# A change to a kernel

A Trainium2 kernel in Tile for eight cores. Each change is traced through the code before it is run; then its result is given, and at the end why.

## The inputs

From the reference program:

~~~python
D_MODEL = 1024
BATCH = 1
SEQ = 256
DEPTH = 2
N_MIXERS = 2
MOBA_HEADS = 16
MOBA_HEAD_DIM = D_MODEL // MOBA_HEADS
MOBA_BLOCK = 256
MOBA_TOPK = 3
MOBA_QCHUNK = 128
GMLP_EXPAND = 6
GMLP_DV = GMLP_EXPAND * D_MODEL // 2
GMLP_GROUPS = 8
GMLP_GROUP_DIM = GMLP_DV // GMLP_GROUPS
GMLP_CHUNK = 128
MOE_GROUPS = 8
MOE_EXPERTS_PER_GROUP = 8
MOE_EXPERTS = MOE_GROUPS * MOE_EXPERTS_PER_GROUP
MOE_TOPK = 2
MOE_D_EXPERT = D_MODEL // 4
MOE_ROW_BLOCK = 128
LN_EPS = 1e-5
DEEPNORM_ALPHA = (2.0 * DEPTH) ** 0.25
DEEPNORM_BETA = (8.0 * DEPTH) ** -0.25
N_MOBA_LAYERS = (DEPTH + 1) // 2
N_GMLP_LAYERS = DEPTH // 2
kernel_name = "hybrid_moba_gmlp_hmoe_deepnorm"
_drawn_inputs = setup_float32
def setup_float32(seed: int = 0) -> dict:
    key = jax.random.key(0)
    ks = jax.random.split(key, 24)
    D, E, F = D_MODEL, MOE_EXPERTS, MOE_D_EXPERT
    nrm = lambda k, shape, s: jax.random.normal(k, shape, jnp.float32) * s
    return {
        "x": nrm(ks[0], (BATCH, SEQ, D), 1.0),
        "moba_w_qkv": nrm(ks[1], (N_MOBA_LAYERS, D, 3 * D), D ** -0.5),
        "moba_w_o": nrm(ks[2], (N_MOBA_LAYERS, D, D), D ** -0.5 * DEEPNORM_BETA),
        "gmlp_w_in": nrm(ks[3], (N_GMLP_LAYERS, D, 2 * GMLP_DV), D ** -0.5),
        "gmlp_b_in": nrm(ks[4], (N_GMLP_LAYERS, 2 * GMLP_DV), 0.02),
        "gmlp_ln_g": 1.0 + nrm(ks[5], (N_GMLP_LAYERS, GMLP_DV), 0.02),
        "gmlp_ln_b": nrm(ks[6], (N_GMLP_LAYERS, GMLP_DV), 0.02),
        "gmlp_w_s": nrm(ks[7], (N_GMLP_LAYERS, GMLP_GROUPS, GMLP_CHUNK, GMLP_CHUNK), GMLP_CHUNK ** -0.5),
        "gmlp_b_s": 1.0 + nrm(ks[8], (N_GMLP_LAYERS, GMLP_GROUPS, GMLP_CHUNK), 0.02),
        "gmlp_w_out": nrm(ks[9], (N_GMLP_LAYERS, GMLP_DV, D), GMLP_DV ** -0.5 * DEEPNORM_BETA),
        "ln1_g": 1.0 + nrm(ks[10], (DEPTH, D), 0.02),
        "ln1_b": nrm(ks[11], (DEPTH, D), 0.02),
        "ln2_g": 1.0 + nrm(ks[12], (DEPTH, D), 0.02),
        "ln2_b": nrm(ks[13], (DEPTH, D), 0.02),
        "moe_w_grp": nrm(ks[14], (DEPTH, D, MOE_GROUPS), D ** -0.5),
        "moe_b_grp": nrm(ks[15], (DEPTH, MOE_GROUPS), 0.01),
        "moe_w_rt": nrm(ks[16], (DEPTH, D, E), D ** -0.5),
        "moe_b_rt": nrm(ks[17], (DEPTH, E), 0.01),
        "moe_w1": nrm(ks[18], (DEPTH, E, D, F), D ** -0.5),
        "moe_w3": nrm(ks[19], (DEPTH, E, D, F), D ** -0.5),
        "moe_w2": nrm(ks[20], (DEPTH, E, F, D), F ** -0.5 * DEEPNORM_BETA),
    }
def setup_float32(seed=0):
    import zlib
    import numpy as np
    out = dict(_drawn_inputs(seed))
    spreads = {}
    factors = {'gmlp_b_in': 7.782,
     'gmlp_ln_g': 38.866,
     'gmlp_ln_b': 37.2,
     'gmlp_b_s': 28.008,
     'moe_b_grp': 27.353,
     'moe_b_rt': 23.525}
    for name, (base, spread) in spreads.items():
        noise = np.random.default_rng([zlib.crc32(name.encode()), seed]).standard_normal(out[name].shape)
        drawn = base * np.exp(spread * noise) if base else spread * noise
        out[name] = __import__('jax').numpy.asarray(drawn.astype(out[name].dtype))
    for name, factor in factors.items():
        out[name] = (out[name] * factor).astype(out[name].dtype)
    return out
def setup_inputs():
    return {k: jnp.asarray(v).astype(jnp.bfloat16) for k, v in setup_float32(0).items()}
~~~

## The kernel

This version passes the check below.

~~~python
import numpy as np
import ml_dtypes
import concourse.bass as bass
from concourse import mybir
from contextlib import ExitStack, nullcontext
BF = mybir.dt.bfloat16
F32 = mybir.dt.float32
AF = mybir.ActivationFunctionType
OP = mybir.AluOpType
AX = mybir.AxisListType
P = 128
D = 1024
CE = 32
KOUT = 4
G8 = [list(range(8))]
ALPHA = float((2.0 * 2) ** 0.25)
EPS = 1e-5
AHI = float(np.float32(ALPHA).astype(ml_dtypes.bfloat16))
ALO = ALPHA - AHI
CORES = ("core_a", "core_b", "hbm")
def input_shard_spec():
    return {
        "moba_w_o": (None, CORES, None),
        "gmlp_ln_g": (None, CORES),
        "gmlp_ln_b": (None, CORES),
        "gmlp_w_s": (None, CORES, None, None),
        "gmlp_b_s": (None, CORES, None),
        "gmlp_w_out": (None, CORES, None),
        "moe_w1": (None, CORES, None, None),
        "moe_w3": (None, CORES, None, None),
        "moe_w2": (None, CORES, None, None),
    }
def kernel(tc, ins, outs):
    nc = tc.nc
    out = outs[0]
    MM = nc.tensor.matmul
    V = nc.vector
    A = nc.scalar
    i = np.arange(P)
    eye = (i[:, None] == i[None, :]).astype(np.float32)
    upper = (i[:, None] < i[None, :]).astype(np.float32)
    mask = np.where(i[None, :] <= i[:, None], 0.0, -1e30).astype(np.float32)
    tri = (i[None, :] <= i[:, None]).astype(np.float32)
    ones = np.ones((P, P), np.float32)
    qsel = np.zeros((P, P), np.float32)
    for q in range(4):
        qsel[q, (i // 16) % 4 == q] = 1.0
    cb_np = np.concatenate([eye, mask, upper, tri, ones, -512.0 * eye, qsel, AHI * eye, ALO * eye], axis=1).astype(ml_dtypes.bfloat16)
    blk = ((i[:, None] % 16 == i[None, :] % 16) & (i[:, None] // 64 == i[None, :] // 64)).astype(np.float32) / 1024.0
    iota = np.broadcast_to(np.arange(CE, dtype=np.float32)[None, :] - 512.0, (P, CE))
    extra = np.broadcast_to(np.array([0.0, 256.0 * EPS, -0.5, -0.5] + [CE * m + 0.5 for m in range(1, 8)], np.float32)[None, :], (P, 11))
    cf_np = np.concatenate([blk, iota, extra], axis=1).astype(np.float32)
    cb_d = nc.inline_tensor(cb_np, name="cb_const")
    cf_d = nc.inline_tensor(cf_np, name="cf_const")
    pid = nc.sync.partition_id()
    pid_g = nc.gpsimd.partition_id()
    with ExitStack() as ctx:
        cp = ctx.enter_context(tc.sbuf_pool(name="const", bufs=1))
        wp = ctx.enter_context(tc.sbuf_pool(name="wexp", bufs=11))
        sp = ctx.enter_context(tc.sbuf_pool(name="work", bufs=1))
        rp = ctx.enter_context(tc.sbuf_pool(name="rot", bufs=2))
        pp = ctx.enter_context(tc.psum_pool(name="psA", bufs=4))
        py = ctx.enter_context(tc.psum_pool(name="psY", bufs=1))
        ps = ctx.enter_context(tc.psum_pool(name="psS", bufs=2))
        def bank(dt=F32, n=512):
            return pp.tile([P, n if dt == F32 else 1024], dt, name="bk", tag="A")
        def small(dt=F32):
            return ps.tile([P, 512 if dt == F32 else 1024], dt, name="sm", tag="S")
        wtile = cp.tile([P, 256], BF, name="wtile")
        V.memset(wtile[:], 0.5)
        def pe_fill(src, n):
            d = py.tile([P, 1024], F32, name="pewarm", tag="Y")
            for _ in range(n):
                MM(d[:, 0:256], lhsT=wtile[:, 0:128], rhs=src, start=True, stop=True)
        pe_fill(wtile[:], 18)
        xn = sp.tile([P, 2, 1024], BF, name="xn", tag="xn")
        for h in range(2):
            nc.sync.dma_start(out=xn[:, h, :], in_=ins["x"][0, h * 128:(h + 1) * 128, :])
        cb = cp.tile([P, 9 * P], BF, name="cb")
        nc.scalar.dma_start(out=cb[:, 0:256], in_=cb_d[:, 0:256])
        cf = cp.tile([P, P + CE + 11], F32, name="cf")
        ident = cb[:, 0:128]
        upper_c = cb[:, 256:384]
        mask_c = cb[:, 128:256]
        tri_c = cb[:, 384:512]
        ones_c = cb[:, 512:640]
        m512_c = cb[:, 640:768]
        qsel_c = cb[:, 768:896]
        ahi_c = cb[:, 896:1024]
        alo_c = cb[:, 1024:1152]
        blk_c = cf[:, 0:128]
        iota_c = cf[:, P:P + CE]
        epsv_c = cf[:, P + CE:P + CE + 2]
        half_c = cf[:, P + CE + 2:P + CE + 4]
        lims_c = cf[:, P + CE + 4:P + CE + 11]
        wst = wp.tile([P, 6144], BF, name="wst", tag="w")
        wq = wst[:, 0:3072].rearrange("p (k s c) -> p k s c", k=8, s=3)
        wo = wst[:, 3072:4096]
        for s in range(3):
            src = ins["moba_w_qkv"][0].rearrange("(k p) c -> p k c", p=P)
            nc.sync.dma_start(out=wq[:, :, s, :], in_=src[:, :, bass.ds(pid * 128 + s * 1024, 128)])
        nc.sync.dma_start(out=wo, in_=ins["moba_w_o"][0])
        xo = sp.tile([P, 256], BF, name="xo")
        for q in range(4):
            for h in range(2):
                src = ins["x"][0, h * 128:(h + 1) * 128, q * 256:(q + 1) * 256]
                nc.gpsimd.dma_start(out=xo[h * 64 + q * 16:h * 64 + q * 16 + 16, :], in_=src[bass.ds(pid_g * 16, 16), :])
        nc.gpsimd.dma_start(out=cb[:, 256:1152], in_=cb_d[:, 256:1152])
        nc.gpsimd.dma_start(out=cf[:], in_=cf_d[:, :])
        bin_row = cp.tile([1, 384], BF, name="bin_row")
        bu_row = cp.tile([1, 384], BF, name="bu_row")
        lgb = cp.tile([1, 384], BF, name="lgb")
        brow = cp.tile([1, 384], BF, name="brow")
        bsr = cp.tile([1, 128], BF, name="bsr")
        wsn = cp.tile([P, 128], BF, name="wsn")
        prm = cp.tile([4, 8, 256], BF, name="prm")
        for j, nm in enumerate(["ln1_g", "ln1_b", "ln2_g", "ln2_b"]):
            nc.gpsimd.dma_start(out=prm[:, 2 * j:2 * j + 2, :], in_=ins[nm].rearrange("l (q f) -> q l f", q=4))
        wg = cp.tile([P, 2, 4, 16], BF, name="wg")
        wr = cp.tile([P, 2, 4, 128], BF, name="wr")
        br = cp.tile([1, 2, 72], BF, name="br")
        for l in range(2):
            nc.gpsimd.dma_start(out=wg[:, l], in_=ins["moe_w_grp"][l].rearrange("(q j f) c -> j q (f c)", q=4, f=2))
            nc.gpsimd.dma_start(out=wr[:, l], in_=ins["moe_w_rt"][l].rearrange("(q j f) c -> j q (f c)", q=4, f=2))
        nc.gpsimd.dma_start(out=br[:, :, 0:8], in_=ins["moe_b_grp"][:, :].unsqueeze(0))
        nc.gpsimd.dma_start(out=br[:, :, 8:72], in_=ins["moe_b_rt"][:, :].unsqueeze(0))
        wdmas = []
        def wdma(dst, src):
            d = nc.sync.dma_start(out=dst, in_=src)
            if len(wdmas) >= KOUT:
                tc.add_manual_dep(d.ins, wdmas[-KOUT].ins.name, mybir.DependencyInfo(mybir.DependencyClass.Sync, mybir.DependencyReason.DATA), reason="weight queue depth")
            wdmas.append(d)
        def load_experts(l, es):
            ws = [wp.tile([P, 3, 2048], BF, name="wexp", tag="w") for e in es]
            for js in ((0, 1), (2,)):
                for w, e in zip(ws, es):
                    for j in js:
                        src = ins[("moe_w1", "moe_w3", "moe_w2")[j]][l, e].rearrange("(p k) f -> p (k f)", p=P)
                        for c in range(2):
                            wdma(w[:, j, c * 1024:(c + 1) * 1024], src[:, c * 1024:(c + 1) * 1024])
            return ws
        w_l0 = load_experts(0, range(4)) + load_experts(0, range(4, 8))
        win = wp.tile([P, 8, 768], BF, name="win", tag="w")
        wsrc = ins["gmlp_w_in"][0].rearrange("(k p) c -> p k c", p=P)
        for j, o in ((1, 3072), (0, 0)):
            for k4 in range(0, 8, 4):
                wdma(win[:, k4:k4 + 4, j * 384:(j + 1) * 384], wsrc[:, k4:k4 + 4, bass.ds(pid * 384 + o, 384)])
        wou = wp.tile([P, 6144], BF, name="wou", tag="w")
        wout = wou[:, 0:3072].rearrange("p (k c) -> p k c", k=3)
        for k in range(3):
            wdma(wout[:, k, :], ins["gmlp_w_out"][0].rearrange("(k p) c -> p k c", p=P)[:, k, :])
        w_l1 = load_experts(1, [0])
        def exch(dst, src, **kw):
            with tc.collective(replica_groups=G8, shared_outs=[dst], sems=1) as cc:
                inc = cc.remote_dma_broadcast_einops(dst, src, remote_sem=cc.sems[0], **kw)
                cc.wait_inc(cc.sems[0], inc, acquire=[dst])
        def reduce_scatter(part, nm, xres, after=None):
            rs = sp.tile([P, 8, 256], BF, name="rs_" + nm, tag="rs", bufs=1)
            acc = small()
            with (tc.issue_after(after.ins) if after is not None else nullcontext()):
                MM(acc[:, 0:256], lhsT=ahi_c, rhs=xres[:], start=True, stop=False)
                MM(acc[:, 0:256], lhsT=alo_c, rhs=xres[:], start=False, stop=False)
            exch(rs[:], part[:].rearrange("p h d -> p (h d)"), rearrange="R (S t) (g f) -> S (g t) R f", sizes=dict(g=8, t=16))
            for r in range(8):
                last = MM(acc[:, 0:256], lhsT=ident, rhs=rs[:, r, :], start=False, stop=(r == 7))
            return acc, last
        def layer_norm(acc, g, b, nm):
            st = sp.tile([P, 2], F32, name="st_" + nm, tag="st", bufs=2)
            V.tensor_reduce(out=st[:, 0:1], in_=acc[0][:, 0:256], axis=AX.X, op=OP.add)
            junk = sp.tile([P, 256], F32, name="junk_" + nm, tag="junk", bufs=1)
            A.activation(out=junk[:], in_=acc[0][:, 0:256], func=AF.Square, accum_out=st[:, 1:2])
            s = small()
            with tc.issue_after(acc[1].ins):
                MM(s[:, 0:2], lhsT=blk_c, rhs=epsv_c, start=True, stop=False)
            MM(s[:, 0:2], lhsT=blk_c, rhs=st[:], start=False, stop=True)
            mv = sp.tile([P, 4], F32, name="mv_" + nm, tag="mv", bufs=2)
            V.tensor_copy(mv[:, 0:1], s[:, 0:1])
            V.scalar_tensor_tensor(out=mv[:, 2:3], in0=mv[:, 0:1], scalar=mv[:, 0:1], in1=s[:, 1:2], op0=OP.mult, op1=OP.subtract, reverse1=True)
            nc.gpsimd.tensor_tensor(out=mv[:, 3:4], in0=mv[:, 2:3], in1=half_c[:, 0:1], op=OP.pow)
            t = sp.tile([P, 256], F32, name="lt_" + nm, tag="lt", bufs=1)
            V.scalar_tensor_tensor(out=t[:], in0=acc[0][:, 0:256], scalar=mv[:, 0:1], in1=g, op0=OP.subtract, op1=OP.mult)
            y = sp.tile([P, 256], BF, name="y_" + nm, tag="y_" + nm)
            V.scalar_tensor_tensor(out=y[:], in0=t[:], scalar=mv[:, 3:4], in1=b, op0=OP.mult, op1=OP.add)
            return y
        def own_T(y, nm, pair=False):
            pt = small(BF)
            for fh in range(2):
                nc.tensor.transpose(pt[:, fh * 128:(fh + 1) * 128], y[:].rearrange("p (j f) -> p f j", f=2)[:, fh] if pair else y[:, fh * 128:(fh + 1) * 128], ident)
            yT = sp.tile([P, 2, 4, 2, 16], BF, name="yT_" + nm)
            for fh in range(2):
                V.tensor_copy(yT[:, fh], pt[:, fh * 128:(fh + 1) * 128].rearrange("p (h q t) -> p q h t", h=2, q=4))
            yT = yT[:].rearrange("p a q h t -> p a (q h t)")
            return yT
        def warm(func, src):
            d = rp.tile([1, 1], F32, name="warm", tag="warm")
            A.activation(out=d[:], in_=src, func=func)
        def evac_part(part, h, c, src, k):
            (V.tensor_copy if k % 2 == 0 else A.copy)(part[:, h, c * 512:(c + 1) * 512], src)
        xT = sp.tile([P, 8, 256], BF, name="xT", tag="xT")
        for g in range(4):
            b = bank(BF)
            for kk in range(2):
                k = g * 2 + kk
                for h in range(2):
                    nc.tensor.transpose(b[:, (kk * 2 + h) * 128:(kk * 2 + h + 1) * 128], xn[:, h, k * 128:(k + 1) * 128], ident)
            (V.tensor_copy if g % 2 == 0 else A.copy)(xT[:, 2 * g:2 * g + 2, :], b[:, 0:512].rearrange("p (k n) -> p k n", k=2))
        qk = sp.tile([P, 2, 256], BF, name="qk")
        b = bank()
        for s in range(2):
            for k in range(8):
                MM(b[:, s * 256:(s + 1) * 256], lhsT=wq[:, k, s, :], rhs=xT[:, k, :], start=(k == 0), stop=(k == 7))
        V.tensor_copy(qk[:], b[:].rearrange("p (s n) -> p s n", s=2))
        vv = sp.tile([P, 2, 128], BF, name="vv")
        b = bank()
        for h in range(2):
            for k in range(8):
                MM(b[:, h * 128:(h + 1) * 128], lhsT=xT[:, k, h * 128:(h + 1) * 128], rhs=wq[:, k, 2, :], start=(k == 0), stop=(k == 7))
        A.copy(vv[:], b[:, 0:256].rearrange("p (s n) -> p s n", s=2))
        sc = []
        mx = sp.tile([P, 4], F32, name="mx")
        sums = sp.tile([P, 4], F32, name="sums")
        for a in range(2):
            b = bank()
            sl = slice(a * 64, a * 64 + 64)
            MM(b[:, 0:128], lhsT=qk[sl, 0, 0:128], rhs=qk[sl, 1, 0:128], start=True, stop=False)
            MM(b[:, 0:128], lhsT=ident, rhs=mask_c, start=False, stop=True)
            MM(b[:, 128:384], lhsT=qk[sl, 0, 128:256], rhs=qk[sl, 1, 0:256], start=True, stop=False)
            MM(b[:, 256:384], lhsT=ident, rhs=mask_c, start=False, stop=True)
            V.tensor_reduce(out=mx[:, 2 * a:2 * a + 1], in_=b[:, 0:128], axis=AX.X, op=OP.max)
            V.tensor_reduce(out=mx[:, 2 * a + 1:2 * a + 2], in_=b[:, 128:384], axis=AX.X, op=OP.max)
            sc.append(b)
        nmx = sp.tile([P, 4], F32, name="nmx")
        V.tensor_scalar(out=nmx[:], in0=mx[:], scalar1=-0.125, scalar2=None, op0=OP.mult)
        pm = sp.tile([P, 2, 384], BF, name="pm", tag="um")
        for a in range(2):
            for qi, cs in enumerate([slice(0, 128), slice(128, 384)]):
                c = 2 * a + qi
                A.activation(out=pm[:, a, cs], in_=sc[a][:, cs], func=AF.Exp, bias=nmx[:, c:c + 1], scale=0.125, accum_out=sums[:, c:c + 1])
        rin = sp.tile([P, 4], F32, name="rin")
        V.reciprocal(rin[:], sums[:])
        pTs = sp.tile([P, 2, 384], BF, name="pTs", tag="guT")
        for a in range(2):
            for qi, cs in enumerate([slice(0, 128), slice(128, 384)]):
                c = 2 * a + qi
                V.tensor_scalar(out=pm[:, a, cs], in0=pm[:, a, cs], scalar1=rin[:, c:c + 1], scalar2=None, op0=OP.mult)
            b = bank(BF)
            for j in range(3):
                nc.tensor.transpose(b[:, j * 128:(j + 1) * 128], pm[:, a, j * 128:(j + 1) * 128], ident)
            (V.tensor_copy if a == 0 else A.copy)(pTs[:, a, :], b[:, 0:384])
        ob = bank()
        for a in range(2):
            vs = slice(a * 64, a * 64 + 64)
            MM(ob[vs, 0:128], lhsT=vv[:, 0, vs], rhs=pTs[:, a, 0:128], start=True, stop=True)
            MM(ob[vs, 128:256], lhsT=vv[:, 0, vs], rhs=pTs[:, a, 128:256], start=True, stop=False)
            MM(ob[vs, 128:256], lhsT=vv[:, 1, vs], rhs=pTs[:, a, 256:384], start=False, stop=True)
        oT = sp.tile([P, 256], BF, name="oT")
        V.tensor_copy(oT[:], ob[:, 0:256])
        part = sp.tile([P, 2, 1024], BF, name="part0", tag="part", bufs=1)
        for h in range(2):
            for c in range(2):
                b = bank()
                pl = MM(b[:], lhsT=oT[:, h * 128:(h + 1) * 128], rhs=wo[:, c * 512:(c + 1) * 512], start=True, stop=True)
                evac_part(part, h, c, b[:], h * 2 + c)
        lnp = cp.tile([P, 8, 256], BF, name="lnp")
        for j in range(4):
            b = bank()
            with tc.issue_after(pl.ins):
                MM(b[:], lhsT=qsel_c[0:4, :], rhs=prm[:, 2 * j:2 * j + 2, :], start=True, stop=True)
            A.copy(lnp[:, 2 * j:2 * j + 2, :], b[:].rearrange("p (a f) -> p a f", a=2))
        acc = reduce_scatter(part, "a0", xo, pl)
        x1 = layer_norm(acc, lnp[:, 0, :], lnp[:, 2, :], "l0a")
        def gmlp_params():
            nc.gpsimd.dma_start(out=bin_row[:], in_=ins["gmlp_b_in"][:, bass.ds(pid_g * 384 + 3072, 384)])
            nc.gpsimd.dma_start(out=bu_row[:], in_=ins["gmlp_b_in"][:, bass.ds(pid_g * 384, 384)])
            nc.gpsimd.dma_start(out=lgb[:], in_=ins["gmlp_ln_g"][:, :])
            nc.gpsimd.dma_start(out=brow[:], in_=ins["gmlp_ln_b"][:, :])
            nc.gpsimd.dma_start(out=bsr[:], in_=ins["gmlp_b_s"][0])
            nc.gpsimd.dma_start(out=wsn[:], in_=ins["gmlp_w_s"][0, 0])
        prepped = {}
        def gmlp_prep():
            wsm = cp.tile([P, 128], BF, name="wsm")
            V.tensor_tensor(out=wsm[:], in0=wsn[:], in1=tri_c, op=OP.mult)
            b = bank(BF)
            nc.tensor.transpose(b[:, 0:128], wsm[:], ident)
            wsT = cp.tile([P, 128], BF, name="wsT")
            V.tensor_copy(wsT[:], b[:, 0:128])
            b = bank()
            MM(b[0:1, 0:128], lhsT=ones_c[:, 0:1], rhs=wsT[:], start=True, stop=True)
            w1f = cp.tile([1, 128], F32, name="w1f")
            V.tensor_copy(w1f[:], b[0:1, 0:128])
            w1hi = cp.tile([1, 128], BF, name="w1hi")
            V.tensor_copy(w1hi[:], w1f[:])
            w1lo = cp.tile([1, 128], BF, name="w1lo")
            V.tensor_tensor(out=w1lo[:], in0=w1f[:], in1=w1hi[:], op=OP.subtract)
            bias = cp.tile([P, 3, 128], F32, name="bias")
            b = bank()
            for kt in range(3):
                ks = slice(kt * 128, kt * 128 + 128)
                MM(b[:, ks], lhsT=brow[0:1, ks], rhs=w1hi[:], start=True, stop=False)
                MM(b[:, ks], lhsT=brow[0:1, ks], rhs=w1lo[:], start=False, stop=False)
                MM(b[:, ks], lhsT=ones_c[0:1, :], rhs=bsr[:], start=False, stop=True)
            V.tensor_copy(bias[:], b[:, 0:384].rearrange("p (k t) -> p k t", k=3))
            gcol = cp.tile([P, 6], F32, name="gcol")
            b = bank()
            for kt in range(3):
                ks = slice(kt * 128, kt * 128 + 128)
                MM(b[:, kt:kt + 1], lhsT=lgb[0:1, ks], rhs=ones_c[0:1, 0:1], start=True, stop=True)
                MM(b[:, 3 + kt:4 + kt], lhsT=bu_row[:, ks], rhs=ones_c[0:1, 0:1], start=True, stop=True)
            V.tensor_copy(gcol[:], b[:, 0:6])
            prepped.update(wsT=wsT, bias=bias, gcol=gcol)
        def route(l, y):
            T = 32
            yT = own_T(y, f"m{l}", pair=True)
            lg = small()
            for c0, c1, wt in ((0, 8, wg), (8, 72, wr)):
                for k in range(8):
                    n = c1 - c0
                    MM(lg[0:T, c0:c1], lhsT=yT[:, k % 2, (k // 2) * 32:(k // 2) * 32 + 32], rhs=wt[:, l, k // 2, (k % 2) * n:(k % 2) * n + n], start=(k == 0), stop=False)
                last = MM(lg[0:T, c0:c1], lhsT=ones_c[0:1, 0:T], rhs=br[:, l, c0:c1], start=False, stop=True)
            pe_fill(yT.rearrange("p a m -> p (a m)"), 18)
            r = sp.tile([T, 8], F32, name=f"r{l}", tag="r")
            V.tensor_reduce(out=r[:, 1:2], in_=lg[0:T, 0:8], axis=AX.X, op=OP.max, negate=True)
            eg = sp.tile([T, 8], F32, name=f"eg{l}", tag="eg")
            A.activation(out=eg[:], in_=lg[0:T, 0:8], func=AF.Exp, bias=r[:, 1:2], accum_out=r[:, 2:3])
            oh = sp.tile([T, 8], F32, name=f"oh{l}", tag="oh")
            V.tensor_scalar(out=oh[:], in0=lg[0:T, 0:8], scalar1=r[:, 1:2], scalar2=0.0, op0=OP.add, op1=OP.is_equal)
            sel = sp.tile([T, 8, 8], F32, name=f"sel{l}", tag="sel")
            V.tensor_tensor(out=sel[:], in0=lg[0:T, 8:72].rearrange("p (g e) -> p e g", g=8), in1=oh[:].unsqueeze(1).broadcast_to([T, 8, 8]), op=OP.mult)
            el = sp.tile([T, 8], F32, name=f"el{l}", tag="el")
            V.tensor_reduce(out=el[:], in_=sel[:], axis=AX.X, op=OP.add)
            V.tensor_reduce(out=r[:, 3:4], in_=el[:], axis=AX.X, op=OP.max, negate=True)
            ee = sp.tile([T, 8], F32, name=f"ee{l}", tag="ee")
            A.activation(out=ee[:], in_=el[:], func=AF.Exp, bias=r[:, 3:4])
            t8 = sp.tile([T, 8], F32, name=f"t8{l}", tag="t8")
            V.max(out=t8[:], in_=el[:])
            gt = sp.tile([T, 8], F32, name=f"gt{l}", tag="gt")
            V.scalar_tensor_tensor(out=gt[:], in0=el[:], scalar=t8[:, 1:2], in1=ee[:], op0=OP.is_ge, op1=OP.mult, accum_out=r[:, 4:5])
            V.tensor_tensor(out=r[:, 5:6], in0=r[:, 4:5], in1=r[:, 2:3], op=OP.mult)
            V.reciprocal(r[:, 6:7], r[:, 5:6])
            gs = sp.tile([T, 8, 8], BF, name=f"gs{l}", tag="gs")
            gs_i = V.scalar_tensor_tensor(out=gs[:], in0=oh[:].unsqueeze(2).broadcast_to([T, 8, 8]), scalar=r[:, 6:7], in1=gt[:].unsqueeze(1).broadcast_to([T, 8, 8]), op0=OP.mult, op1=OP.mult)
            warm(AF.Silu, ee[0:1, 0:1])
            return gs
        def moe(l, y, weights):
            xg_n = sp.tile([P, 2, 1024], BF, name=f"xnat{l}", tag="xnat", bufs=1)
            Mx = sp.tile([P, 2, 8], BF, name=f"Mx{l}", tag="Mx")
            xg2 = xg_n[:].rearrange("p h d -> p (h d)")
            Mx2 = Mx[:].rearrange("p h c -> p (h c)")
            with tc.collective(replica_groups=G8, shared_outs=[xg2, Mx2], sems=2) as cc:
                inc0 = cc.remote_dma_broadcast_einops(xg2, y[:], remote_sem=cc.sems[0], repeat="R (g t) f -> S (R t) (g f)", sizes=dict(g=8, t=16))
                gs = route(l, y)
                inc1 = cc.remote_dma_broadcast_einops(Mx2, gs[:], remote_sem=cc.sems[1], rearrange="R (h t) S c -> S (R t) (h c)", sizes=dict(h=2, t=16))
                cc.wait_inc(cc.sems[0], inc0, acquire=[xg2])
                cc.wait_inc(cc.sems[1], inc1, acquire=[Mx2])
            mk = sp.tile([P, 2, 8], BF, name=f"mk{l}", tag="mk")
            V.tensor_scalar(out=mk[:], in0=Mx[:], scalar1=0.0, scalar2=None, op0=OP.is_gt)
            pos = small()
            MM(pos[:, 0:16], lhsT=upper_c, rhs=mk[:].rearrange("p h e -> p (h e)"), start=True, stop=False)
            MM(pos[:, 0:16], lhsT=m512_c, rhs=mk[:].rearrange("p h e -> p (h e)"), start=False, stop=False)
            MM(pos[:, 8:16], lhsT=ones_c, rhs=mk[:, 0, :], start=False, stop=True)
            MM(pos[:, 16:24], lhsT=ones_c, rhs=mk[:, 0, :], start=True, stop=False)
            MM(pos[:, 16:24], lhsT=ones_c, rhs=mk[:, 1, :], start=False, stop=True)
            posb = sp.tile([P, 2, 8], F32, name=f"pos{l}", tag="posb")
            V.tensor_copy(posb[:], pos[:, 0:16].rearrange("p (h e) -> p h e", h=2))
            cmax = sp.tile([P, 2], F32, name=f"cmax{l}", tag="cmax")
            V.tensor_reduce(out=cmax[:, 0:1], in_=pos[:, 16:24], axis=AX.X, op=OP.max)
            over = sp.tile([P, 8], F32, name=f"over{l}", tag="over")
            V.tensor_scalar(out=over[:, 0:7], in0=lims_c, scalar1=cmax[:, 0:1], scalar2=None, op0=OP.is_lt, op1=OP.add, accum_out=cmax[:, 1:2])
            nx = sp.tile([P, 1], mybir.dt.int32, name=f"nx{l}", tag="nx")
            V.tensor_copy(nx[:], cmax[:, 1:2])
            part = sp.tile([P, 2, 1024], BF, name=f"partm{l}", tag="part", bufs=1)
            xv = xg_n[:].rearrange("p h (j k) -> p h k j", k=8)
            def half_ffn(hf, xg, SelG, yo, SelT):
                hb = small()
                for k in range(8):
                    for e in range(4):
                        w = weights[hf * 4 + e]
                        MM(hb[e * 32:(e + 1) * 32, :], lhsT=xg[:, k, e * 32:e * 32 + 32], rhs=w[:, 0:2, k * 256:(k + 1) * 256], start=(k == 0), stop=(k == 7), tile_position=(0, e * 32))
                sg = rp.tile([P, 256], BF, name="sg", tag="sg")
                A.activation(out=sg[:], in_=hb[:, 0:256], func=AF.Silu)
                u = rp.tile([P, 256], BF, name="u", tag="u")
                V.tensor_tensor(out=u[:], in0=sg[:], in1=hb[:, 256:512], op=OP.mult)
                tb = small(BF)
                for fh in range(2):
                    nc.tensor.transpose(tb[:, fh * 128:(fh + 1) * 128], u[:].rearrange("p (f two) -> p two f", two=2)[:, fh], ident)
                uT = rp.tile([P, 2, 128], BF, name="uT", tag="uT")
                V.tensor_copy(uT[:], tb[:, 0:256].rearrange("p (f s) -> p f s", f=2))
                Y = py.tile([P, 1024], F32, name="Y", tag="Y")
                for c in range(2):
                    for fh in range(2):
                        for e in range(4):
                            w2 = weights[hf * 4 + e][:, 2, :].rearrange("p (two n) -> p two n", two=2)
                            MM(Y[e * 32:(e + 1) * 32, c * 512:(c + 1) * 512], lhsT=uT[:, fh, e * 32:(e + 1) * 32], rhs=w2[:, fh, c * 512:(c + 1) * 512], start=(fh == 0), stop=(fh == 1), tile_position=(0, e * 32))
                V.tensor_copy(yo[:, 0:512], Y[:, 0:512])
                A.copy(yo[:, 512:1024], Y[:, 512:1024])
                sT = small(BF)
                for h in range(2):
                    nc.tensor.transpose(sT[:, h * 128:(h + 1) * 128], SelG[:, h].rearrange("p e j -> p (e j)"), ident)
                V.tensor_copy(SelT[:], sT[:, 0:256].rearrange("p (h n) -> p h n", h=2))
                return sg
            def scatter(banks, SelT, yo, first, last):
                for h in range(2):
                    for c in range(2):
                        MM(banks[h, c][:], lhsT=SelT[:, h, :], rhs=yo[:, c * 512:(c + 1) * 512], start=first, stop=last)
            def moe_pass(extra):
                if extra:
                    V.tensor_scalar(out=posb[:], in0=posb[:], scalar1=-float(CE), scalar2=None, op0=OP.add)
                Sel = sp.tile([P, 2, 8, CE], BF, name="Sel", tag="Sel")
                for h in range(2):
                    V.tensor_tensor(out=Sel[:, h], in0=iota_c.unsqueeze(1).broadcast_to([P, 8, CE]), in1=posb[:, h, :].unsqueeze(2).broadcast_to([P, 8, CE]), op=OP.is_equal)
                SelG = sp.tile([P, 2, 8, CE], BF, name="SelG", tag="SelG")
                selg_i = nc.gpsimd.tensor_tensor(out=SelG[:], in0=Sel[:], in1=Mx[:].unsqueeze(3).broadcast_to([P, 2, 8, CE]), op=OP.mult)
                if l == 0 and not extra:
                    with tc.issue_after(selg_i.ins):
                        gmlp_params()
                xgT = sp.tile([P, 8, 256], BF, name="xgT", tag="xgT")
                for kb in range(4):
                    b = bank()
                    for k2 in range(2):
                        for h in range(2):
                            MM(b[:, k2 * 256:(k2 + 1) * 256], lhsT=xv[:, h, kb * 2 + k2], rhs=Sel[:, h].rearrange("p e j -> p (e j)"), start=(h == 0), stop=(h == 1))
                    (V.tensor_copy if kb % 2 == 0 else A.copy)(xgT[:, kb * 2:kb * 2 + 2, :], b[:].rearrange("p (k c) -> p k c", k=2))
                ysb = sp.tile([P, 2, 1024], BF, name="ysb", tag="ysb")
                SelT = sp.tile([P, 2, 2, 128], BF, name="SelT", tag="SelT")
                for hf in range(2):
                    sg = half_ffn(hf, xgT[:, :, hf * 128:hf * 128 + 128], SelG[:, :, hf * 4:hf * 4 + 4, :], ysb[:, hf], SelT[:, hf])
                banks = {(h, c): bank() for h in range(2) for c in range(2)}
                for hf in range(2):
                    scatter(banks, SelT[:, hf], ysb[:, hf], hf == 0, hf == 1)
                for h in range(2):
                    for c in range(2):
                        if extra:
                            pv = part[:, h, c * 512:(c + 1) * 512]
                            V.tensor_tensor(out=pv, in0=pv, in1=banks[h, c][:], op=OP.add)
                        else:
                            evac_part(part, h, c, banks[h, c][:], h * 2 + c)
                return sg
            sg = moe_pass(False)
            if l == 0:
                last_silu.append(sg)
            nr = nc.values_load(nx[0:1, 0:1], min_val=0, max_val=7)
            with tc.If(nr > 0, preferred_fallthrough_block=False):
                with tc.For_i(0, nr, 1):
                    moe_pass(True)
            if l == 0:
                gmlp_prep()
            acc = reduce_scatter(part, f"m{l}", y)
            o = layer_norm(acc, lnp[:, 4 + l, :], lnp[:, 6 + l, :], f"l{l}m")
            return o
        last_silu = []
        x2 = moe(0, x1, w_l0)
        warm(AF.Gelu, last_silu[0][0:1, 0:1])
        w_l1 += load_experts(1, range(1, 4)) + load_experts(1, range(4, 8))
        wsT, bias, gcol = prepped["wsT"], prepped["bias"], prepped["gcol"]
        x2oT = own_T(x2, "g")
        x2T = sp.tile([P, 8, 2, 128], BF, name="x2T", tag="xT")
        vall = sp.tile([P, 8, 4], F32, name="vall")
        cctx = tc.collective(replica_groups=G8, shared_outs=[x2T[:].rearrange("p r a m -> p r (a m)"), vall[:]], sems=2)
        cc = cctx.__enter__()
        inc0 = cc.remote_dma_broadcast_einops(x2T[:].rearrange("p r a m -> p r (a m)"), x2oT.rearrange("p a m -> p (a m)"), remote_sem=cc.sems[0], repeat="R p f -> S p R f")
        cc.wait_inc(cc.sems[0], inc0, acquire=[x2T[:].rearrange("p r a m -> p r (a m)")])
        x2v = sp.tile([P, 2, 2, 4, 8, 16], BF, name="x2v", tag="xgT")
        for h in range(2):
            for fh in range(2):
                V.tensor_copy(x2v[:, h, fh], x2T[:, :, fh, :].rearrange("p r (q h t) -> p h q r t", q=4, h=2)[:, h])
        vg = sp.tile([P, 2, 384], F32, name="vg", tag="ysb")
        vst = sp.tile([P, 2, 2], F32, name="vst")
        vj = sp.tile([P, 384], F32, name="vj")
        for h in range(2):
            b = bank()
            for k in range(8):
                MM(b[:, 0:384], lhsT=x2v[:, h, k % 2, k // 2].rearrange("p r t -> p (r t)"), rhs=win[:, k, 384:768], start=(k == 0), stop=False)
            MM(b[:, 0:384], lhsT=ones_c[0:1, :], rhs=bin_row[:], start=False, stop=True)
            A.activation(out=vg[:, h, :], in_=b[:, 0:384], func=AF.Gelu, accum_out=vst[:, h, 0:1])
            V.scalar_tensor_tensor(out=vj[:], in0=vg[:, h, :], scalar=1.0, in1=vg[:, h, :], op0=OP.mult, op1=OP.mult, accum_out=vst[:, h, 1:2])
        inc1 = cc.remote_dma_broadcast_einops(vall[:], vst[:].rearrange("p h s -> p (h s)"), remote_sem=cc.sems[1], repeat="R p f -> S p R f")
        cc.wait_inc(cc.sems[1], inc1, acquire=[vall[:]])
        cctx.__exit__(None, None, None)
        uT = sp.tile([P, 3, 256], BF, name="guT", tag="guT")
        for kt in range(3):
            b = bank()
            for k in range(8):
                rv = x2T[:, :, k % 2, (k // 2) * 32:(k // 2) * 32 + 32].rearrange("p r (h t) -> p h r t", h=2)
                MM(b[:, 0:256], lhsT=win[:, k, kt * 128:(kt + 1) * 128], rhs=rv, start=(k == 0), stop=(k == 7))
            A.activation(out=uT[:, kt, :], in_=b[:, 0:256], func=AF.Gelu, bias=gcol[:, 3 + kt:4 + kt])
        vs = sp.tile([P, 4], F32, name="vs")
        V.tensor_reduce(out=vs[:], in_=vall[:].rearrange("p r f -> p f r"), axis=AX.X, op=OP.add)
        vm = sp.tile([P, 2, 4], F32, name="vm")
        V.tensor_scalar(out=vm[:, :, 0:2], in0=vs[:].rearrange("p (h s) -> p h s", h=2), scalar1=1.0 / 3072, scalar2=None, op0=OP.mult)
        V.tensor_tensor(out=vm[:, :, 2:3], in0=vm[:, :, 0:1], in1=vm[:, :, 0:1], op=OP.mult)
        V.scalar_tensor_tensor(out=vm[:, :, 2:3], in0=vm[:, :, 1:2], scalar=EPS, in1=vm[:, :, 2:3], op0=OP.add, op1=OP.subtract)
        nc.gpsimd.tensor_tensor(out=vm[:, :, 3:4], in0=vm[:, :, 2:3], in1=half_c.unsqueeze(2), op=OP.pow)
        vc = sp.tile([P, 2, 384], BF, name="vc")
        for h in range(2):
            V.tensor_scalar(out=vc[:, h, :], in0=vg[:, h, :], scalar1=vm[:, h, 0:1], scalar2=vm[:, h, 3:4], op0=OP.subtract, op1=OP.mult)
        um = sp.tile([P, 3, 256], BF, name="um", tag="um")
        for kt in range(3):
            b = bank()
            for h in range(2):
                MM(b[:, h * 128:(h + 1) * 128], lhsT=vc[:, h, kt * 128:(kt + 1) * 128], rhs=wsT[:], start=True, stop=True)
            tm = rp.tile([P, 2, 128], F32, name="tm", tag="tm")
            V.scalar_tensor_tensor(out=tm[:], in0=b[:, 0:256].rearrange("p (h t) -> p h t", h=2), scalar=gcol[:, kt:kt + 1], in1=bias[:, kt, :].unsqueeze(1).broadcast_to([P, 2, 128]), op0=OP.mult, op1=OP.add)
            V.tensor_tensor(out=um[:, kt, :].rearrange("p (h t) -> p h t", h=2), in0=tm[:], in1=uT[:, kt, :].rearrange("p (h t) -> p h t", h=2), op=OP.mult)
        part = sp.tile([P, 2, 1024], BF, name="partg", tag="part", bufs=1)
        for h in range(2):
            for c in range(2):
                b = bank()
                for kt in range(3):
                    pl = MM(b[:], lhsT=um[:, kt, h * 128:(h + 1) * 128], rhs=wout[:, kt, c * 512:(c + 1) * 512], start=(kt == 0), stop=(kt == 2))
                evac_part(part, h, c, b[:], h * 2 + c)
        acc = reduce_scatter(part, "g", x2, pl)
        x3 = layer_norm(acc, lnp[:, 1, :], lnp[:, 3, :], "l1a")
        x4 = moe(1, x3, w_l1)
        z = sp.tile([P, 2, 1024], BF, name="z", tag="xn")
        exch(z[:].rearrange("p h d -> p (h d)"), x4[:], repeat="R (g t) f -> S (R t) (g f)", sizes=dict(g=8, t=16))
        for h in range(2):
            nc.sync.dma_start(out=out[0, h * 128:(h + 1) * 128, :], in_=z[:, h, :])
~~~

## The check

Each version is built for the chip and then run in the instruction-level simulator with its race detector on. The run must end, and the outputs must be finite and agree with the reference within bounds. A version can fail by a data race, a semaphore race, a deadlock, NaN or inf, wrong values, a read of memory that it has not written, or a refusal by the build. The simulator fills memory that was never written with NaN and refuses most reads of bytes that still belong to an earlier tile. Tile gives a tile its slot at its first write; tiles of one tag take their slots in the order in which the code first writes them, while other ready work may be reordered; a deadlock over slots is found when the kernel is built.

## Change 1, to the kernel above

~~~diff
--- before.py
+++ after.py
@@ -69,7 +69,7 @@
         wtile = cp.tile([P, 256], BF, name="wtile")
         V.memset(wtile[:], 0.5)
         def pe_fill(src, n):
-            d = py.tile([P, 1024], F32, name="pewarm", tag="Y")
+            d = py.tile([P, 512], F32, name="pewarm", tag="Y0")
             for _ in range(n):
                 MM(d[:, 0:256], lhsT=wtile[:, 0:128], rhs=src, start=True, stop=True)
         pe_fill(wtile[:], 18)
@@ -317,7 +317,7 @@
                     n = c1 - c0
                     MM(lg[0:T, c0:c1], lhsT=yT[:, k % 2, (k // 2) * 32:(k // 2) * 32 + 32], rhs=wt[:, l, k // 2, (k % 2) * n:(k % 2) * n + n], start=(k == 0), stop=False)
                 last = MM(lg[0:T, c0:c1], lhsT=ones_c[0:1, 0:T], rhs=br[:, l, c0:c1], start=False, stop=True)
-            pe_fill(yT.rearrange("p a m -> p (a m)"), 18)
+            pe_fill(yT.rearrange("p a m -> p (a m)"), 24)
             r = sp.tile([T, 8], F32, name=f"r{l}", tag="r")
             V.tensor_reduce(out=r[:, 1:2], in_=lg[0:T, 0:8], axis=AX.X, op=OP.max, negate=True)
             eg = sp.tile([T, 8], F32, name=f"eg{l}", tag="eg")
@@ -370,78 +370,94 @@
             V.tensor_copy(nx[:], cmax[:, 1:2])
             part = sp.tile([P, 2, 1024], BF, name=f"partm{l}", tag="part", bufs=1)
             xv = xg_n[:].rearrange("p h (j k) -> p h k j", k=8)
-            def half_ffn(hf, xg, SelG, yo, SelT):
-                hb = small()
-                for k in range(8):
-                    for e in range(4):
-                        w = weights[hf * 4 + e]
-                        MM(hb[e * 32:(e + 1) * 32, :], lhsT=xg[:, k, e * 32:e * 32 + 32], rhs=w[:, 0:2, k * 256:(k + 1) * 256], start=(k == 0), stop=(k == 7), tile_position=(0, e * 32))
-                sg = rp.tile([P, 256], BF, name="sg", tag="sg")
-                A.activation(out=sg[:], in_=hb[:, 0:256], func=AF.Silu)
-                u = rp.tile([P, 256], BF, name="u", tag="u")
-                V.tensor_tensor(out=u[:], in0=sg[:], in1=hb[:, 256:512], op=OP.mult)
-                tb = small(BF)
-                for fh in range(2):
-                    nc.tensor.transpose(tb[:, fh * 128:(fh + 1) * 128], u[:].rearrange("p (f two) -> p two f", two=2)[:, fh], ident)
-                uT = rp.tile([P, 2, 128], BF, name="uT", tag="uT")
-                V.tensor_copy(uT[:], tb[:, 0:256].rearrange("p (f s) -> p f s", f=2))
-                Y = py.tile([P, 1024], F32, name="Y", tag="Y")
-                for c in range(2):
-                    for fh in range(2):
-                        for e in range(4):
-                            w2 = weights[hf * 4 + e][:, 2, :].rearrange("p (two n) -> p two n", two=2)
-                            MM(Y[e * 32:(e + 1) * 32, c * 512:(c + 1) * 512], lhsT=uT[:, fh, e * 32:(e + 1) * 32], rhs=w2[:, fh, c * 512:(c + 1) * 512], start=(fh == 0), stop=(fh == 1), tile_position=(0, e * 32))
-                V.tensor_copy(yo[:, 0:512], Y[:, 0:512])
-                A.copy(yo[:, 512:1024], Y[:, 512:1024])
-                sT = small(BF)
-                for h in range(2):
-                    nc.tensor.transpose(sT[:, h * 128:(h + 1) * 128], SelG[:, h].rearrange("p e j -> p (e j)"), ident)
-                V.tensor_copy(SelT[:], sT[:, 0:256].rearrange("p (h n) -> p h n", h=2))
-                return sg
-            def scatter(banks, SelT, yo, first, last):
-                for h in range(2):
-                    for c in range(2):
-                        MM(banks[h, c][:], lhsT=SelT[:, h, :], rhs=yo[:, c * 512:(c + 1) * 512], start=first, stop=last)
-            def moe_pass(extra):
-                if extra:
-                    V.tensor_scalar(out=posb[:], in0=posb[:], scalar1=-float(CE), scalar2=None, op0=OP.add)
-                Sel = sp.tile([P, 2, 8, CE], BF, name="Sel", tag="Sel")
+            def gather(alt):
+                Sel = sp.tile([P, 2, 8, CE], BF, name="Sel", tag="um" if alt else "Sel")
                 for h in range(2):
                     V.tensor_tensor(out=Sel[:, h], in0=iota_c.unsqueeze(1).broadcast_to([P, 8, CE]), in1=posb[:, h, :].unsqueeze(2).broadcast_to([P, 8, CE]), op=OP.is_equal)
-                SelG = sp.tile([P, 2, 8, CE], BF, name="SelG", tag="SelG")
+                SelG = sp.tile([P, 2, 8, CE], BF, name="SelG", tag="guT" if alt else "SelG")
                 selg_i = nc.gpsimd.tensor_tensor(out=SelG[:], in0=Sel[:], in1=Mx[:].unsqueeze(3).broadcast_to([P, 2, 8, CE]), op=OP.mult)
-                if l == 0 and not extra:
+                if l == 0 and not alt:
                     with tc.issue_after(selg_i.ins):
                         gmlp_params()
-                xgT = sp.tile([P, 8, 256], BF, name="xgT", tag="xgT")
+                xgT = sp.tile([P, 8, 256], BF, name="xgT", tag="xT" if alt else "xgT")
                 for kb in range(4):
                     b = bank()
                     for k2 in range(2):
                         for h in range(2):
                             MM(b[:, k2 * 256:(k2 + 1) * 256], lhsT=xv[:, h, kb * 2 + k2], rhs=Sel[:, h].rearrange("p e j -> p (e j)"), start=(h == 0), stop=(h == 1))
                     (V.tensor_copy if kb % 2 == 0 else A.copy)(xgT[:, kb * 2:kb * 2 + 2, :], b[:].rearrange("p (k c) -> p k c", k=2))
-                ysb = sp.tile([P, 2, 1024], BF, name="ysb", tag="ysb")
-                SelT = sp.tile([P, 2, 2, 128], BF, name="SelT", tag="SelT")
-                for hf in range(2):
-                    sg = half_ffn(hf, xgT[:, :, hf * 128:hf * 128 + 128], SelG[:, :, hf * 4:hf * 4 + 4, :], ysb[:, hf], SelT[:, hf])
+                SelT = sp.tile([P, 2, 2, 128], BF, name="SelT", tag="junk" if alt else "SelT")
+                ysb = sp.tile([P, 2, 1024], BF, name="ysb", tag="xn" if alt else "ysb")
+                return xgT, SelG, SelT, ysb
+            def stage_h(pas, hf):
+                xgT = pas[0]
+                hb = small()
+                for k in range(8):
+                    for e in range(4):
+                        w = weights[hf * 4 + e]
+                        o = hf * 128 + e * 32
+                        last = MM(hb[e * 32:(e + 1) * 32, :], lhsT=xgT[:, k, o:o + 32], rhs=w[:, 0:2, k * 256:(k + 1) * 256], start=(k == 0), stop=(k == 7), tile_position=(0, e * 32))
+                sg = rp.tile([P, 256], BF, name="sg", tag="sg")
+                A.activation(out=sg[:], in_=hb[:, 0:256], func=AF.Silu)
+                u = rp.tile([P, 256], BF, name="u", tag="u")
+                V.tensor_tensor(out=u[:], in0=sg[:], in1=hb[:, 256:512], op=OP.mult)
+                return u, sg, last
+            def stage_y(pas, hf, u):
+                _, SelG, SelT, ysb = pas
+                tb = small(BF)
+                for fh in range(2):
+                    nc.tensor.transpose(tb[:, fh * 128:(fh + 1) * 128], u[:].rearrange("p (f two) -> p two f", two=2)[:, fh], ident)
+                for h in range(2):
+                    nc.tensor.transpose(tb[:, 256 + h * 128:384 + h * 128], SelG[:, h, hf * 4:hf * 4 + 4, :].rearrange("p e j -> p (e j)"), ident)
+                uT = rp.tile([P, 2, 128], BF, name="uT", tag="uT")
+                V.tensor_copy(uT[:], tb[:, 0:256].rearrange("p (f s) -> p f s", f=2))
+                A.copy(SelT[:, hf], tb[:, 256:512].rearrange("p (h n) -> p h n", h=2))
+                for c in range(2):
+                    Y = py.tile([P, 512], F32, name="Y", tag=f"Y{c}")
+                    for fh in range(2):
+                        for e in range(4):
+                            w2 = weights[hf * 4 + e][:, 2, :].rearrange("p (two n) -> p two n", two=2)
+                            MM(Y[e * 32:(e + 1) * 32, :], lhsT=uT[:, fh, e * 32:(e + 1) * 32], rhs=w2[:, fh, c * 512:(c + 1) * 512], start=(fh == 0), stop=(fh == 1), tile_position=(0, e * 32))
+                    (V.tensor_copy if c == 0 else A.copy)(ysb[:, hf, c * 512:(c + 1) * 512], Y[:])
+            def ffn_scatter(passes, add):
+                units = [(p, hf) for p in passes for hf in range(2)]
+                us = {}
+                us[0] = stage_h(*units[0])
+                for i, (p, hf) in enumerate(units):
+                    if i + 1 < len(units):
+                        us[i + 1] = stage_h(*units[i + 1])
+                        with tc.issue_after(us[i + 1][2].ins):
+                            stage_y(p, hf, us[i][0])
+                    else:
+                        stage_y(p, hf, us[i][0])
                 banks = {(h, c): bank() for h in range(2) for c in range(2)}
-                for hf in range(2):
-                    scatter(banks, SelT[:, hf], ysb[:, hf], hf == 0, hf == 1)
-                for h in range(2):
+                for i, (p, hf) in enumerate(units):
                     for c in range(2):
-                        if extra:
-                            pv = part[:, h, c * 512:(c + 1) * 512]
+                        for h in range(2):
+                            MM(banks[h, c][:], lhsT=p[2][:, hf, h, :], rhs=p[3][:, hf, c * 512:(c + 1) * 512], start=(i == 0), stop=(i == len(units) - 1))
+                for c in range(2):
+                    for h in range(2):
+                        pv = part[:, h, c * 512:(c + 1) * 512]
+                        if add:
                             V.tensor_tensor(out=pv, in0=pv, in1=banks[h, c][:], op=OP.add)
                         else:
-                            evac_part(part, h, c, banks[h, c][:], h * 2 + c)
-                return sg
-            sg = moe_pass(False)
+                            (V.tensor_copy if h == 0 else A.copy)(pv, banks[h, c][:])
+                return us[0][1]
+            def next_slots():
+                V.tensor_scalar(out=posb[:], in0=posb[:], scalar1=-float(CE), scalar2=None, op0=OP.add)
+            p0 = gather(False)
+            nr = nc.values_load(nx[0:1, 0:1], min_val=0, max_val=7)
+            with tc.If(nr > 0, preferred_fallthrough_block=False) as cmp:
+                next_slots()
+                ffn_scatter([p0, gather(True)], False)
+                with tc.If(nr > 1, preferred_fallthrough_block=False):
+                    with tc.For_i(1, nr, 1):
+                        next_slots()
+                        ffn_scatter([gather(True)], True)
+            with cmp.Else():
+                ffn_scatter([p0], False)
             if l == 0:
-                last_silu.append(sg)
-            nr = nc.values_load(nx[0:1, 0:1], min_val=0, max_val=7)
-            with tc.If(nr > 0, preferred_fallthrough_block=False):
-                with tc.For_i(0, nr, 1):
-                    moe_pass(True)
+                warm(AF.Gelu, part[0:1, 0, 0:1])
             if l == 0:
                 gmlp_prep()
             acc = reduce_scatter(part, f"m{l}", y)
@@ -449,7 +465,6 @@
             return o
         last_silu = []
         x2 = moe(0, x1, w_l0)
-        warm(AF.Gelu, last_silu[0][0:1, 0:1])
         w_l1 += load_experts(1, range(1, 4)) + load_experts(1, range(4, 8))
         wsT, bias, gcol = prepped["wsT"], prepped["bias"], prepped["gcol"]
         x2oT = own_T(x2, "g")
~~~

### Trace

1. Hunks in order.
 - `pe_fill`: the tile becomes `[P, 512]` F32 under tag `Y0` in psY, where it was `[P, 1024]` under `Y`.
 - `route`: 24 fill matmuls where there were 18.
 - MoE body: `moe_pass`, `half_ffn` and `scatter` become `gather`, `stage_h`, `stage_y`, `ffn_scatter` and `next_slots`. Alternate tiles use tags `um`, `guT`, `xT`, `junk`, `xn`. PSUM tags become `Y0` and `Y1`. Control flow becomes If/Else with a nested If and loop. `warm(AF.Gelu, ...)` now reads `part`.
 - The old `warm` after `moe(0, ...)` is removed.

2. PSUM space. psA has 4 bufs of one bank, giving 4. psS has 2. psY has tags `Y0` and `Y1`, each `[P, 512]` F32, 2 KiB, with bufs=1, giving 2. The sum is 8 of 8 banks, as before (`Y` was two banks). The fill writes `d[:, 0:256]`, inside 512 columns; rhs `yT` has 2*128 = 256 columns. Nothing reads `d`, so the next `Y0` tile needs only the fill matmuls finished. The space fits exactly.

3. SBUF tag sizes, per partition. Alternate `Sel` is 2*8*32*2 = 1024 bytes in `um` (2*384*2 = 1536). `SelG` is 1024 in `guT` (1536). `xgT` is 4096 in `xT` (4096). `SelT` is 2*2*128*2 = 1024 in `junk` (256*4 = 1024). `ysb` is 4096 in `xn` (4096). No tag grows.

4. Are the borrowed slots free when the alternates are first written?
 - Layer 0: `pm`, `pTs`, `xT` and `xn` have their last readers in attention. `junk_l0a` is only written, by the Square activation. All precede `moe(0, ...)` in code.
 - Layer 1: `um` is last read by the `partg` matmuls, `guT` by the product into `um`, `x2T` by the u-projection matmuls, and `junk_l1a` precedes `x3`. `xn` was last held by layer 0's alternate `ysb`.
 - Later users include `junk_l0m`, `x2T`, gMLP's `guT` and `um`, and `z`. All come after the branch and no alternate is read afterwards. No tile waits on a later one.

5. `x2T` and `z` are written by peers. Could a peer write into `xT` or `xn` while this core still runs its alternate pass? Both are named in `shared_outs` of a collective, whose ready signal the peers wait for. The slot's earlier tile is released by its accessors first. A core in the If path merely signals later, and the peers stall until then.

6. Pass count by hand. `nx` counts limits 32.5, 64.5, ..., 224.5 below the largest expert count.
 - Count 20: `nr` = 0, Else, `ffn_scatter([p0], False)`: one pass.
 - Count 40: `nr` = 1, If: p0 uses positions 0..31; `next_slots` subtracts 32; the alternate pass covers 32..63; the nested If is skipped.
 - Count 100: `nr` = 3, `For_i(1, 3, 1)` runs twice, covering 64..95 and 96..127.
 - Count 256: `nr` = 7, the loop runs six times, reaching 255.
 `gather(False)` reads `posb` before the first in-place subtraction, and Tile orders that write after the read. Coverage is complete.

7. psS slots over the two-pass case, units 0..3. First writes run hb0, hb1, tb0, hb2, tb1, hb3, tb2, tb3 on two slots.
 - tb0 takes hb0's slot after sg0 and u0 read it.
 - hb2 takes whichever slot frees first, hb1's after sg1 and u1 or tb0's after the `uT` and `SelT` copies.
 - tb1 takes the other of those two slots once it is free; hb3 takes whichever of hb2's and tb1's frees first.
 The `issue_after` edges put stage_y(0) behind hb1's last matmul, stage_y(1) behind hb2's, and stage_y(2) behind hb3's. Does any of those hb tiles need the stage_y held behind it? hb1 needs only an earlier psS tile, hb2 needs hb1's readers or tb0's, and hb3 needs hb2's readers or tb1's. None does, so there is no cycle.

8. rot pool, bufs=2. u2 needs u0 released by the transposes of stage_y(0), traced before stage_y(1) and held only behind hb1. u3 needs u1, read by stage_y(1), which waits on hb2's matmuls and not on u3. sg2 needs sg0, read by u0. `uT` frees at the Y matmuls. These advance too.

9. `stage_y` bank use. `tb` is `[P, 1024]` BF, one 2 KiB bank. Four transposes fill columns 0:512, in unit-step even runs, which the Trainium skill's PSUM page requires for 2-byte transpose outputs to land where addressed. Both the VectorE and ScalarE copies read this bank; that page calls even read against read a collision, but both operands belong to one tile, whose two-engine accesses Tile serializes per bank. `SelG[:, h, hf*4:hf*4+4, :]` flattens to a contiguous 128 columns.

10. Accumulation. Each `banks[h, c]` is a whole bank, with `start` at unit 0 and `stop` at the last of 2 or 4 units, so no group's first matmul clears another's bits. For unit 0, `p[2][:, 0, h, :]` and `p[3][:, 0, c*512:...]` name the same slots that `stage_y` wrote at `hf` = 0. First writes follow (0,0), (1,0), (0,1), (1,1) over four A slots, after the gather banks are drained. Y's row groups go to separate quadrants by their output slices `Y[e * 32:(e + 1) * 32, :]`, each with its own `start`.

11. First writes under control flow. `part`, and p0's `SelT` and `ysb`, are now first written inside the If, and written again inside the Else. Is any byte read without a write on some path? In the If, `ffn_scatter(..., False)` writes all four `pv` quarters before the nested loop adds to them. In the Else, it writes all four too. `SelT[:, hf]` and both halves of `ysb[:, hf]` are written for each unit before the scatter on either path. Data is therefore complete on both. The slots' previous holders (`part0`, `partg`, `vg`, and layer 0's tiles) are released before the block in code. How slot waits are placed for two exclusive branches is not on the printed lines, so this remains the residual risk. `Else` directly follows its If, since the nested If closes inside it.

12. Remaining lines. `warm(AF.Gelu, part[0:1, 0, 0:1])` reads a finite BF element after both branches, and writes a scratch `[1, 1]`. `last_silu` stays empty, but its reader was removed. `i`, `o` and `last` are locals of their functions. `nx` is written by VectorE before `values_load`. `gmlp_params` still runs once, in layer 0's `gather(False)`. No GpSimd operand is in PSUM.

13. Weighing. No fault follows from the printed lines. The riskiest new access is `part`, first written in one of two exclusive branches and read by `reduce_scatter`; `ffn_scatter([p0], False)` in the Else and the two-pass call in the If close it by writing every quarter. Should this forecast be wrong, slot allocation across the branches would be the likeliest place. The forecast is a pass.

Verdict before the run: it passes the check (chance of passing: 77 in 100).

### Result

The version passed the check.

## Why change 1 passed

A near version deadlocked:

~~~text
concourse.bass_interp.DeadlockException: Deadlock detected!
Tile SelG_909 (needed by I-892, BassTileConditionalBlock from kernel.py::453) is waiting for a slot of tag 'SelG' (without tag= or offset=, a tile's tag is its name) of pool 'work' (bufs=1); all of that tag's slots are held by SelG_525.
If the tiles on a line above must be live at the same time, raise bufs= for their tag or give some of them another tag.
Core 0 deadlocked waiting for tile slot SelG_909 (space=SB, bytes=131072, tag=Some("SelG_work_105")) in instruction I-892
~~~

From that version to this one:

~~~diff
--- before.py
+++ after.py
@@ -454,5 +454,5 @@
                     with tc.For_i(1, nr, 1):
                         next_slots()
-                        ffn_scatter([gather(False)], True)
+                        ffn_scatter([gather(True)], True)
             with cmp.Else():
                 ffn_scatter([p0], False)
~~~

The place that could most easily have broken is the slots that `p0 = gather(False)` keeps. `SelG` is written before the branch, but `stage_y` reads it in both arms: in `ffn_scatter([p0, gather(True)], False)` and, later in the code, in `ffn_scatter([p0], False)` under `cmp.Else()`. Pool `work` has bufs=1, so p0's slot of tag `SelG` stays held past the whole If arm.

The loop body therefore must not ask for that tag. `ffn_scatter([gather(True)], True)` puts its tiles under `um`, `guT`, `xT`, `junk` and `xn`. Their previous holder, the alternate pass in the If, has its last readers in the `ffn_scatter` call before the loop, so those slots are free.

The near version's only differing line calls `gather(False)` there. The message shows `SelG_909` waiting for tag `SelG`, "all of that tag's slots are held by SelG_525"; Only `gather(False)` writes that tag, and in each `moe` call of the near version it runs for p0 and then in the loop body, so SelG_525 is p0's tile; its one reader after the loop in the code is the Else. `Sel`, written earlier in `gather`, is not named, which fits: p0's `Sel` is read only inside `gather`, before the branch.

The rule comes from the message and the one-slot pool in the code: a tile waits for a slot while another live tile holds the only slot of its tag, and here it is the conditional block I-892 that needs the slot.

On a chip. No chip run of this version is shown, and a pass in the simulator leaves that open.

The trace in hindsight. Steps 4 and 11 came nearest. Step 4 showed the alternate slots free at the branch, but it did not follow the loop's `gather(True)` against the alternate pass before it, nor say that p0, made before the If and read in both arms, stays live through the If. Step 11 left the slot waits of two exclusive branches as "the residual risk", and step 13 named slot allocation as the likeliest place to be wrong. The near version failed just there, so the doubt was well placed but was closed by the result, not by a line. The pass settles it for this build. Step 5 rested on a ready signal whose code is not printed.

To carry over. When a tile made before an If is read in both arms, treat its slot as held through the first arm. Check that every tile written in that arm, loops included, uses another tag or a spare buffer.
